# A change to a kernel

A Trainium2 kernel in Tile. Each change is traced through the code before it is run; then its result is given, and at the end why.

## The inputs

From the reference program:

~~~python
D_MODEL = 1024
BATCH = 1
SEQ = 1024
DEPTH = 1
HEAD_DIM = 64
D_MIX = D_MODEL
DIFF_HEADS = (3 * D_MIX) // (8 * HEAD_DIM)
DIFF_DV = HEAD_DIM
DIFF_DK = HEAD_DIM // 2
DSA_HEADS = (3 * D_MIX) // (8 * HEAD_DIM)
DSA_DH = HEAD_DIM
DSA_LATENT = 2 * HEAD_DIM
N_IDX_HEADS = 8
D_IDX = 64
DSA_TOPK_MAX = 256
RET_HEADS = D_MIX // HEAD_DIM - DIFF_HEADS - DSA_HEADS
RET_DK = HEAD_DIM
RET_DV = HEAD_DIM
RET_CHUNK = 128
Q_BLOCK = 128
ROPE_BASE = 10000.0
NORM_EPS = 1e-6
NEG = -1e30
IDX_SCALE = (N_IDX_HEADS ** -0.5) * (D_IDX ** -0.5)
IN_SIZES = (
    DIFF_HEADS * 2 * DIFF_DK,
    DIFF_HEADS * 2 * DIFF_DK,
    DIFF_HEADS * DIFF_DV,
    DSA_HEADS * DSA_DH,
    DSA_LATENT,
    N_IDX_HEADS * D_IDX,
    D_IDX,
    N_IDX_HEADS,
    RET_HEADS * RET_DK,
    RET_HEADS * RET_DK,
    RET_HEADS * RET_DV,
    D_MIX,
)
IN_COLS = sum(IN_SIZES)
kernel_name = "hymba_style_diff_dsa_retention_trunk"
_drawn_inputs = setup_inputs
def setup_inputs(seed: int = 0) -> dict:
    key = jax.random.key(seed)
    ks = jax.random.split(key, 11)
    f32 = jnp.float32
    x = jax.random.normal(ks[0], (BATCH, SEQ, D_MODEL), f32)
    attn_norm = 1.0 + 0.02 * jax.random.normal(ks[1], (DEPTH, D_MODEL), f32)
    w_in = jax.random.normal(ks[2], (DEPTH, D_MODEL, IN_COLS), f32) * D_MODEL ** -0.5
    diff_lambda = 0.1 * jax.random.normal(ks[3], (DEPTH, 4, DIFF_DK), f32)
    diff_norm = 1.0 + 0.02 * jax.random.normal(ks[4], (DEPTH, DIFF_DV), f32)
    kv_norm = 1.0 + 0.02 * jax.random.normal(ks[5], (DEPTH, DSA_LATENT), f32)
    w_uk = jax.random.normal(ks[6], (DEPTH, DSA_HEADS, DSA_DH, DSA_LATENT), f32) * DSA_LATENT ** -0.5
    w_uv = jax.random.normal(ks[7], (DEPTH, DSA_HEADS, DSA_LATENT, DSA_DH), f32) * DSA_LATENT ** -0.5
    ret_norm = 1.0 + 0.02 * jax.random.normal(ks[8], (DEPTH, RET_DV), f32)
    w_out = jax.random.normal(ks[9], (DEPTH, D_MIX, D_MODEL), f32) * (D_MIX ** -0.5) * (2 * DEPTH) ** -0.5
    final_norm = 1.0 + 0.02 * jax.random.normal(ks[10], (D_MODEL,), f32)
    return {"x": x, "attn_norm": attn_norm, "w_in": w_in, "diff_lambda": diff_lambda,
            "diff_norm": diff_norm, "kv_norm": kv_norm, "w_uk": w_uk, "w_uv": w_uv,
            "ret_norm": ret_norm, "w_out": w_out, "final_norm": final_norm}
def setup_inputs(seed=0):
    import zlib
    import numpy as np
    out = dict(_drawn_inputs(seed))
    spreads = {}
    factors = {'attn_norm': 4.254,
     'diff_lambda': 3.831,
     'diff_norm': 8.0,
     'kv_norm': 8.0,
     'ret_norm': 8.0,
     'final_norm': 2.922}
    for name, (base, spread) in spreads.items():
        noise = np.random.default_rng([zlib.crc32(name.encode()), seed]).standard_normal(out[name].shape)
        drawn = base * np.exp(spread * noise) if base else spread * noise
        out[name] = __import__('jax').numpy.asarray(drawn.astype(out[name].dtype))
    for name, factor in factors.items():
        out[name] = (out[name] * factor).astype(out[name].dtype)
    return out
~~~

## The kernel

This version passes the check below.

~~~python
import math
from contextlib import ExitStack
import numpy as np
import concourse.bass as bass
import concourse.tile as tile
from concourse import mybir
from concourse.masks import make_identity
F = mybir.dt.float32
FR = mybir.dt.float32r
BF = mybir.dt.bfloat16
I32 = mybir.dt.int32
AF = mybir.ActivationFunctionType
OP = mybir.AluOpType
PSUM = bass.MemoryType.PSUM
S = 1024
D = 1024
NB = 8
KC = 8
TOPK = 256
NEG = -1e30
EPS = 1e-6
LAM_INIT = 0.8 - 0.6 * math.exp(-0.3 * 0)
IDX_SCALE = (8 ** -0.5) * (64 ** -0.5)
C_DQ, C_DK, C_DV, C_SQ, C_CKV, C_IQ, C_IK, C_RQ, C_RK, C_RV, C_G = (
    0, 384, 768, 1152, 1536, 1664, 2176, 2248, 2504, 2760, 3016)
WA = 384 + 72
C_R = (C_RQ, C_RK, C_RV)
K = {'mk': 'up ky', 'mp': 's2 g5 g4', 'rt': ('hl', 'pq'), 's0': ('gg', 'gg', 'ag', 'gg', 'vg', 'gg', 'vg', 'vg'), 'xp': 2, 'bufs': (8, 3, 3, 5, 3, 4, 1), 'pp': (7,), 'rot': 0, 'order': 'g0 g1 k1 q1 k2', 'order2': 'q2 g2 rq g6 s0 ck g7 s1 M g3 rv rk | ', 'wd': 36, 'wt': 13, 'wg': 119, 'gw': 56, 'rw': 26, 'rx': 132, 'pw': 40, 'ow': 84, 'nf': 2, 'ev': 200, 'late': 8, 'de': ('aa', 'aa', 'aa'), 'da': 'ax', 'gd': (7, 4, 2), 'hlp': 'sqkk', 'tkp': '', 'vt': 'v', 'rs': 'x', 'nv': 1, 'dn': 'v', 'ws': 'gg', 'oe': ('av', 'gg'), 'one': 0, 'idx': (42, 40), 'iqs': 'iq2 iq3 q0 k0'}
NST, NP, NPQ, NW, NHL, NHALF, NY = K["bufs"]
def _tables():
    inv = (np.float32(10000.0) ** (-np.arange(32, dtype=np.float32) / np.float32(32))).astype(np.float32)
    ang = (np.arange(S, dtype=np.float32)[:, None] * inv[None, :]).astype(np.float32)
    trig = np.concatenate([np.cos(ang.astype(np.float64)), np.sin(ang.astype(np.float64))], 1)
    lg = np.log(1.0 - 2.0 ** (-5.0 - np.arange(4.0)))
    p = np.arange(S, dtype=np.float64)[:, None] + 1.0
    decay = np.concatenate([np.exp(p * lg), np.exp(-p * lg) * 64 ** -0.5], 1)
    return trig.astype(np.float32), decay.astype(np.float32)
def mix(*streams):
    live = [[g, float(total), 0.0] for g, total in streams]
    while live:
        s = min(live, key=lambda v: v[2] / v[1])
        try:
            c = next(s[0])
            s[2] += c
            yield c
        except StopIteration:
            live.remove(s)
def interleave(*streams):
    for _ in mix(*streams):
        pass
def drain(*gens):
    for g in gens:
        for _ in g:
            pass
class Trunk:
    def __init__(self, ctx, tc, ins, out):
        self.tc, self.nc = tc, tc.nc
        self.i, self.out = ins, out
        self.sb = ctx.enter_context(tc.tile_pool(name="sb", bufs=1))
        self.ps = ctx.enter_context(tc.tile_pool(name="ps", bufs=1, space=PSUM))
        self.dr = ctx.enter_context(tc.tile_pool(name="dr", bufs=1, space=bass.MemoryType.DRAM))
        self.n = 0
        self.late = []
        self.qd, self.gd, self.rt = {}, {}, {}
        self.yo = {c: self.dram(f"yo{c}", [128, S]) for c in (0, 1, 2)}
        self.gr = self.dram("gr", [2, 128, S])
        self.gd[6], self.gd[7] = self.gr[0], self.gr[1]
        self.yd = [self.dram(f"yd{j}", [8, 128, 512]) for j in range(2)]
    def name(self, base):
        self.n += 1
        return f"{base}{self.n}"
    def slot(self, base, shape, dt=F):
        return self.sb.tile(shape, dt, name=self.name(base), tag="st", bufs=NST)
    def ptile(self, n):
        return self.sb.tile([128, n], F, name=self.name("pp"), tag="p", bufs=NP)
    def half(self, base, shape=(128, 512), dt=F):
        return self.sb.tile(list(shape), dt, name=self.name(base), tag="h", bufs=NHALF)
    def dram(self, base, shape, dt=F):
        return self.dr.tile(shape, dt, name=base, tag=base)
    def const(self, base, shape, dt=F):
        return self.sb.tile(shape, dt, name=base, tag=base)
    def pS(self):
        return self.ps.tile([128, 1024], F, name=self.name("pS"), tag="S", bufs=2)
    def pB(self, shape=(128, 512)):
        return self.ps.tile(list(shape), F, name=self.name("pB"), tag="B", bufs=2)
    def pG(self, shape=(128, 512)):
        return self.ps.tile(list(shape), F, name=self.name("pG"), tag="G", bufs=2)
    def cp(self, eng, out, in_):
        if eng == "a":
            self.nc.scalar.activation(out, in_, AF.Copy)
        elif eng == "x":
            self.nc.any.tensor_copy(out=out, in_=in_)
        elif eng == "v":
            self.nc.vector.tensor_copy(out, in_)
        else:
            self.nc.gpsimd.tensor_scalar(out, in_, 1.0, 0.0, op0=OP.mult, op1=OP.add)
    def split(self, hi, lo, src, e1="a", e2="v"):
        self.cp(e1, hi, src)
        (self.nc.vector if e2 == "v" else self.nc.gpsimd).tensor_tensor(lo, src, hi.bitcast(F), OP.subtract)
    def mv(self, out, in_):
        self.nc.sync.dma_start(out.bitcast(F), in_.bitcast(F))
    def mm3(self, ps, wh, wl, xh, xl, start, stop):
        mm = self.nc.tensor.matmul
        mm(ps, wh, xh, start=start, stop=False)
        mm(ps, wh, xl, start=False, stop=False)
        mm(ps, wl, xh, start=False, stop=stop)
    def setup(self):
        nc, i = self.nc, self.i
        nc.scalar.preload_act_table_set("natural_log_exp_and_others")
        self.ident = self.const("ident", [128, 128])
        make_identity(nc, self.ident)
        self.gb = self.ptile(1024)
        nc.scalar.dma_start(self.gb, bass.AP(tensor=i["attn_norm"].tensor, offset=i["attn_norm"].offset,
                                             ap=[[0, 128], [1, 1024]]))
        self.x = {}
        for b in range(NB):
            self.x[b] = self.slot("x", [128, 1024])
            nc.sync.dma_start(self.x[b], i["x"][0, b * 128:(b + 1) * 128, :])
            if b == K["xp"] - 1:
                self.wide()
        self.uh = self.sb.tile([128, KC, S], FR, name="uh", tag="uh")
        self.ul = self.sb.tile([128, KC, S], FR, name="ul", tag="ul")
        self.cb = self.const("cb", [128, 1024], BF)
        nc.gpsimd.memset(self.cb, 0.0)
        nc.gpsimd.affine_select(out=self.cb[:, 896:], in_=self.cb[:, 896:], compare_op=OP.is_ge, fill=NEG,
                                base=0, pattern=[[-1, 128]], channel_multiplier=1)
        self.ct = self.const("ct", [128, 128])
        nc.vector.memset(self.ct, 1.0)
        self.bd = self.const("bd", [128, 128])
        nc.vector.memset(self.bd, 0.0)
        for a in range(2):
            nc.vector.memset(self.bd[a * 64:(a + 1) * 64, a * 64:(a + 1) * 64], 1.0)
    def setup_late(self):
        nc, i = self.nc, self.i
        def ld(out, in_):
            self.tc.keep_in_program_order(nc.sync.dma_start(out, in_))
        self.g2 = {}
        for key in ("diff_norm", "ret_norm"):
            t = self.const("c_" + key, [128, 1])
            for a in range(2):
                ld(t[a * 64:(a + 1) * 64, :], i[key].rearrange("o p -> p o"))
            self.g2[key] = t
        nc.vector.tensor_scalar(self.g2["diff_norm"], self.g2["diff_norm"], 1.0 - LAM_INIT, None, op0=OP.mult)
        self.kvg = self.const("kvg", [128, 1])
        ld(self.kvg, i["kv_norm"].rearrange("o p -> p o"))
        dl = self.half("dl", [128, 4, 32])
        ld(dl, bass.AP(tensor=i["diff_lambda"].tensor, offset=i["diff_lambda"].offset,
                       ap=[[0, 128], [32, 4], [1, 32]]))
        pr = self.half("pr", [128, 2, 32])
        nc.vector.tensor_tensor(pr, dl[:, 0:4:2, :], dl[:, 1:4:2, :], OP.mult)
        e = self.const("lam2", [128, 2])
        nc.vector.tensor_reduce(e, pr, axis=mybir.AxisListType.X, op=OP.add)
        nc.scalar.activation(e, e, AF.Exp)
        self.nlam = self.const("nlam", [128, 1])
        nc.vector.tensor_tensor(self.nlam, e[:, 1:2], e[:, 0:1], OP.subtract)
        nc.vector.tensor_scalar(self.nlam, self.nlam, -LAM_INIT, None, op0=OP.add)
        m1 = self.sb.tile([128, NB, 72], F, name="trigdec", tag="m1")
        self.trig, self.dec = m1[:, :, 0:64], m1[:, :, 64:72]
        ld(self.trig, i["trig"].rearrange("(b p) c -> p b c", p=128))
        ld(self.dec, i["decay"].rearrange("(b p) c -> p b c", p=128))
    def rstd_small(self, ss, n, tag):
        nc = self.nc
        w = ss.shape[1]
        t = self.sb.tile([128, 3, w], F, name=self.name("rs"), tag=tag, bufs=2)
        v, r, q = (t[:, j] for j in range(3))
        nc.vector.tensor_scalar(v, ss, 1.0 / n, EPS, op0=OP.mult, op1=OP.add)
        nc.scalar.activation(r, v, AF.Ln)
        nc.scalar.activation(r, r, AF.Exp, scale=-0.5)
        nc.vector.scalar_tensor_tensor(q, r, v, r, op0=OP.mult, op1=OP.mult)
        nc.vector.tensor_scalar(q, q, -0.5, 1.5, op0=OP.mult, op1=OP.add)
        nc.vector.tensor_tensor(r, r, q, OP.mult)
        return r
    def prep_a(self, b):
        nc = self.nc
        xt = self.x[b]
        junk = self.half("junk", [128, 1024], BF)
        ss = self.sb.tile([128, 1], F, name=self.name("ss"), tag="ss", bufs=2)
        nc.scalar.activation(junk, xt, AF.Square, accum_out=ss)
        r = self.rstd_small(ss, D, "rs1")
        nc.vector.scalar_tensor_tensor(xt, xt, r, self.gb, op0=OP.mult, op1=OP.mult)
    def prep_b(self, b):
        nc = self.nc
        xt = self.x.pop(b)
        p = self.pS()
        for k in range(KC):
            nc.tensor.transpose(p[:, k * 128:(k + 1) * 128], xt[:, k * 128:(k + 1) * 128], self.ident)
        pv = p.rearrange("p (k s) -> p k s", k=KC)
        sl = slice(b * 128, (b + 1) * 128)
        self.split(self.uh[:, :, sl], self.ul[:, :, sl], pv)
    def wtile(self, base, shape, dt=FR):
        return self.sb.tile([128] + shape, dt, name=self.name(base), tag="w", bufs=NW)
    def rtile(self, shape):
        return self.sb.tile([128] + shape, F, name=self.name("wr"), tag="wr", bufs=2)
    def wide(self):
        raws = []
        for k0 in range(0, KC, 2):
            tag, bufs = ("pq", NPQ) if k0 < 2 * NPQ else ("hl", NHL)
            raw = self.sb.tile([128, 2, WA], F, name=self.name("wr"), tag=tag, bufs=bufs)
            for a, b, c in ((0, 384, C_DV), (384, WA, C_IK)):
                self.nc.sync.dma_start(raw[:, :, a:b], self.i["w_in"][
                    0, k0 * 128:(k0 + 2) * 128, c:c + b - a].rearrange("(k p) c -> p k c", p=128))
            raws.append(raw)
        self.dvw = raws
    def wsplit(self, c0, w):
        hs, ls = [], []
        if w == WA:
            big = [self.sb.tile([128, 4, w], FR, name=self.name("wb"), tag="pt", bufs=2) for _ in range(2)]
            big += [self.sb.tile([128, 2, w], FR, name=self.name("wb"), tag="hl", bufs=NHL) for _ in range(2)]
            big += [self.wtile("wb", [2, w]) for _ in range(2)]
            hs = [big[k // 4][:, k % 4] for k in range(KC)]
            ls = [big[2 + k // 2][:, k % 2] for k in range(KC)]
            for k in range(KC):
                self.split(hs[k], ls[k], self.dvw[k // 2][:, k % 2], *K["s0"][k])
            return hs, ls
        n = 1024 // w
        for k0 in range(0, KC, n):
            h, l = (self.wtile("w" + x, [n, w]) for x in "hl")
            for j in range(0, n, n // 2):
                raw = self.rtile([n // 2, w])
                self.nc.sync.dma_start(raw, self.i["w_in"][0, (k0 + j) * 128:(k0 + j + n // 2) * 128,
                                                           c0:c0 + w].rearrange("(k p) c -> p k c", p=128))
                self.split(h[:, j:j + n // 2], l[:, j:j + n // 2], raw, *K["ws"])
            hs += [h[:, j] for j in range(n)]
            ls += [l[:, j] for j in range(n)]
        return hs, ls
    def evict(self, evac, *args):
        with self.tc.high_priority(offset=K["ev"]):
            evac(*args)
    def gemm(self, unit):
        kind, c0, width, evac = unit
        hs, ls = self.wsplit(c0, width)
        mm = self.nc.tensor.matmul
        for j in range(2 if kind == "b" else NB):
            n = 512 if kind == "b" else 128
            ps = self.pG((128, 512 if kind == "b" else width))
            sl = slice(j * n, (j + 1) * n)
            for k in range(KC):
                uh, ul = self.uh[:, k, sl], self.ul[:, k, sl]
                if kind == "b":
                    self.mm3(ps, hs[k], ls[k], uh, ul, k == 0, k == KC - 1)
                else:
                    mm(ps, uh, hs[k], start=k == 0, stop=False)
                    mm(ps, uh, ls[k], start=False, stop=False)
                    mm(ps, ul, hs[k], start=False, stop=k == KC - 1)
                if k == KC - 1:
                    self.evict(evac, j, ps)
                yield 0.64 if kind == "b" else 0.32 * width / 256
    def to_dram(self, key, n=2):
        r = 128 // n
        d = self.qd[key] = self.dram("q" + key, [n, 2, r, S])
        def evac(half, ps):
            sl = slice(half * 512, half * 512 + 512)
            t = self.sb.tile([128, 2, 512], FR, name=self.name("hl"), tag="hl", bufs=NHL)
            if key[:2] in K["hlp"]:
                nc = self.nc
                f, lo, hi = t[:, 1].bitcast(F), t[:, 1], t[:, 0]
                nc.scalar.activation(f, ps, AF.Copy)
                self.cp("g", hi, f)
                nc.gpsimd.tensor_tensor(lo, f, hi.bitcast(F), OP.subtract)
            else:
                self.split(t[:, 0], t[:, 1], ps)
            for g in range(n):
                self.nc.sync.dma_start(d[g][:, :, sl].rearrange("c p s -> p c s"), t[g * r:(g + 1) * r].bitcast(F))
        return evac
    def stack(self, key, g, order, c0=0, c1=S, q=None):
        n, _, r, _ = self.qd[key].shape
        if q is None:
            q = self.slot("st", [128, S], FR)
        d = self.qd[key][g]
        o = 0
        while o < len(order):
            two = order[o:o + 2] == "hl"
            src = d.rearrange("c p s -> (c p) s") if two else d["hl".index(order[o])]
            w = 2 if two else 1
            self.nc.sync.dma_start(q[o * r:(o + w) * r, c0:c1].bitcast(F), src[:, c0:c1])
            o += w
        return q
    def idx_scores(self, t):
        nc = self.nc
        if t == 0:
            self.sc, self.sct = {}, {}
            for grp in ((7,), (6,), (5,), (4, 2), (3,)):
                n = sum(128 * (b + 1) for b in grp)
                t_ = self.slot("sc", [128, 1024]) if grp != (3,) else self.const("sc3", [128, 512])
                self.sct[grp[0]] = t_
                o = 0
                for b in grp:
                    self.sc[b] = t_[:, o:o + 128 * (b + 1)]
                    o += 128 * (b + 1)
        for a in range(2):
            h = 2 * t + a
            q2 = self.stack(f"iq{t}", a, "hl")
            for b in range(NB - 1, 1, -1):
                n = 128 * (b + 1)
                p = self.pS()
                for c in range(0, n, 512):
                    e = min(n, c + 512)
                    qb = q2[:, b * 128:(b + 1) * 128]
                    nc.tensor.matmul(p[:, c:e], qb, self.kkh[:, c:e], start=True, stop=False)
                    nc.tensor.matmul(p[:, c:e], qb, self.kkl[:, c:e], start=False, stop=True)
                rel = self.ptile(n)
                nc.scalar.activation(rel, p[:, :n], AF.Relu)
                acc, iw = self.sc[b], self.iw[:, b, h:h + 1]
                if h == 0:
                    nc.vector.tensor_scalar(acc, rel, iw, None, op0=OP.mult)
                else:
                    nc.vector.scalar_tensor_tensor(acc, rel, iw, acc, op0=OP.mult, op1=OP.add)
                if h == 7:
                    nc.vector.tensor_tensor(acc[:, n - 128:], acc[:, n - 128:], self.cb[:, 896:], OP.add)
                yield n / 1024 * 1.2
    def topk(self):
        nc = self.nc
        gd = K["gd"]
        ga = tuple(b for b in range(7, 1, -1) if b not in gd)
        nv = {b: 128 * (b + 1) for b in range(2, NB)}
        sc = self.sc
        jv = self.sb.tile([128, 1024], BF, name="jv", tag="jv", bufs=1)
        ja = self.const("ja", [128, 1024], mybir.dt.int8)
        hb = self.sb.tile([128, 1024], BF, name="hb", tag="hb", bufs=1)
        nc.gpsimd.tensor_scalar(hb, sc[7].bitcast(BF)[:, 1::2], 1.0, 0.0, op0=OP.mult, op1=OP.add)
        cols = {b: j for j, b in enumerate(gd + ga)}
        nd_, nc_ = len(gd), len(cols)
        thr = self.const("thr", [128, nc_])
        for b, j in cols.items():
            nc.vector.memset(thr[:, j:j + 1], nv[b] - TOPK + 0.5 if b in gd else float(nv[b] - 2 * TOPK + 1))
        c = self.const("tk_c", [128, nc_], I32)
        m = self.const("tk_m", [128, nc_], I32)
        cnt = self.const("tk_n", [128, nc_])
        def count(b, t, op, bit=0):
            j = cols[b]
            nc.vector.tensor_scalar(jv[:, :nv[b]], hb if b == 7 and bit >= 16 else sc[b], t, 0.0, op0=op, op1=OP.add,
                                    accum_out=cnt[:, j:j + 1])
        def cut(b):
            return c[:, cols[b]:cols[b] + 1].bitcast(F)
        for b in gd + ga:
            count(b, 0.0, OP.is_ge)
            yield 0.8
        nc.vector.tensor_scalar(m, cnt, float(TOPK), -1.0, op0=OP.is_lt, op1=OP.mult)
        nc.vector.tensor_scalar(c, m, 1 << 30, None, op0=OP.bitwise_xor)
        for bit in range(30, -1, -1):
            nxt = (1 << bit) >> 1
            for b in ga:
                nc.scalar.activation(ja[:, :nv[b]], sc[b], AF.Sign, bias=cut(b), scale=-1.0,
                                     accum_out=cnt[:, cols[b]:cols[b] + 1])
            yield 0.8
            for b in gd:
                count(b, cut(b), OP.is_lt, bit)
            nc.vector.tensor_tensor(cnt, cnt, thr, OP.is_gt)
            nc.vector.tensor_scalar(m, cnt, float(1 << bit), float(nxt), op0=OP.mult, op1=OP.add)
            nc.vector.tensor_tensor(c, m, c, OP.bitwise_xor)
            yield 1.6
        w = self.const("tk_w", [128, 2, len(ga)])
        for b in ga:
            count(b, cut(b), OP.is_gt)
        cf = c[:, nd_:].bitcast(F)
        nc.vector.scalar_tensor_tensor(w[:, 0], cf, -1.0, cf, op0=OP.mult, op1=OP.max)
        nc.vector.tensor_scalar(w[:, 1], cnt[:, nd_:], float(TOPK), 2.0 ** -24 * (1 + 2.0 ** -10), op0=OP.is_ge,
                                op1=OP.mult)
        nc.vector.tensor_tensor(w[:, 0], w[:, 0], w[:, 1], OP.mult)
        nc.vector.tensor_tensor(cf, cf, w[:, 0], OP.add)
        yield 2.4
        A, C, T3 = (self.sct[b].bitcast(BF) for b in (7, 5, 3))
        self.bias = {0: self.cb[:, 896:], 1: self.cb[:, 768:], 7: A[:, :1024], 6: A[:, 1024:1920], 5: C[:, :768],
                     4: C[:, 768:1408], 3: T3[:, :512], 2: T3[:, 512:896]}
        self.cut = cut
    def ties(self, blocks):
        nc = self.nc
        for b in blocks:
            n, T = 128 * (b + 1), self.cut(b)
            sg = self.sb.tile([128, 1024], BF, name=self.name("sg"), tag="jv", bufs=1)[:, :n]
            eq = self.sb.tile([128, 1024], BF, name=self.name("eq"), tag="hb", bufs=1)[:, :n]
            pre = self.sc[b]
            nd = self.sb.tile([128, 1], F, name=self.name("nd"), tag="nd", bufs=2)
            nc.scalar.activation(sg, pre, AF.Sign, bias=T, scale=-1.0, accum_out=nd)
            nc.vector.tensor_scalar(eq, sg, 0.0, 1.0, op0=OP.is_equal, op1=OP.mult)
            nc.vector.tensor_tensor_scan(pre, eq, eq, 0.0, OP.add, OP.bypass)
            nc.vector.tensor_scalar(nd, nd, pre[:, n - 1:n], 0.5, op0=OP.add, op1=OP.mult)
            nc.vector.tensor_scalar(nd, nd, TOPK - n / 2.0, None, op0=OP.add)
            nc.vector.scalar_tensor_tensor(eq, pre, nd, sg, op0=OP.is_gt, op1=OP.add)
            nc.vector.tensor_scalar(self.bias[b], eq, 0.5, NEG, op0=OP.is_gt, op1=OP.mult)
            yield n / 1024 * 5
    def pair(self, tag, bufs):
        t = self.sb.tile([128, 2, 512], F, name=self.name(tag), tag=tag, bufs=bufs)
        return t[:, 0], t[:, 1]
    def rms_cs(self, y, tmp, p, gain, ones):
        nc = self.nc
        sq, v, r = tmp
        nc.scalar.activation(sq, y, AF.Square)
        nc.tensor.matmul(p, ones, sq, start=True, stop=True)
        nc.vector.tensor_scalar(v, p, 1.0 / (64 if ones is self.bd else 128), EPS, op0=OP.mult, op1=OP.add)
        nc.scalar.activation(r, v, AF.Ln)
        nc.scalar.activation(r, r, AF.Exp, scale=-0.5)
        nc.gpsimd.tensor_tensor(sq, r, r, OP.mult)
        nc.gpsimd.tensor_tensor(sq, sq, v, OP.mult)
        nc.gpsimd.tensor_scalar(sq, sq, -0.5, 1.5, op0=OP.mult, op1=OP.add)
        nc.vector.scalar_tensor_tensor(y, y, gain, r, op0=OP.mult, op1=OP.mult)
        nc.vector.tensor_tensor(y, y, sq, OP.mult)
    def raw_store(self, c, a, g, o):
        t = self.sb.tile([128, 128], F, name=self.name("yo"), tag="yo", bufs=NY)
        self.cp(K["rs"], t, o)
        for u in range(2):
            q = (2 * g + u) * 128
            self.nc.sync.dma_start(self.yo[c][a * 64:(a + 1) * 64, q:q + 128], t[u * 64:(u + 1) * 64])
    def finish(self, c, half, gain, bufs, p):
        nc = self.nc
        y, g, v, r = bufs
        hs = slice(half * 512, half * 512 + 512)
        nc.sync.dma_start(y, self.yo[c][:, hs])
        self.rms_cs(y, (g, v, r), p, self.g2[gain], self.bd)
        nc.sync.dma_start(v, self.gd[c][:, hs])
        nc.gpsimd.tensor_tensor(y, y, v, OP.mult)
        nc.sync.dma_start(self.yd[half][c], y)
    def ret_evac(self, key):
        nc = self.nc
        x = "qkv".index(key)
        if not hasattr(self, "rd"):
            self.rd = self.dram("rd", [128, NB, 3, 256])
        def evac(b, ps):
            t = self.sb.tile([128, 1024], F, name=self.name("rt"), tag="hl", bufs=NHL)
            dst = t[:, 512:768]
            if key == "v":
                nc.scalar.activation(dst, ps, AF.Copy)
            else:
                t12 = t[:, 0:512].rearrange("p (x h a c) -> p x h a c", x=2, h=4, a=2)
                t1, t2 = t12[:, 0], t12[:, 1]
                eng = nc.vector
                eng = nc.vector
                if K["rot"]:
                    nc.scalar.activation(t[:, 768:1024], ps, AF.Copy)
                    ps, eng = t[:, 768:1024], nc.gpsimd
                pv = ps.rearrange("p (h a c) -> p h a c", h=4, a=2)
                cs = self.trig[:, b, 0:32][:, None, None, :].to_broadcast([128, 4, 2, 32])
                sn = self.trig[:, b, 32:64][:, None, None, :].to_broadcast([128, 4, 2, 32])
                eng.tensor_tensor(t1, pv, cs, OP.mult)
                eng.tensor_tensor(t2, pv, sn, OP.mult)
                dv = dst.rearrange("p (h a c) -> p h a c", h=4, a=2)
                nc.gpsimd.tensor_tensor(dv[:, :, 0], t1[:, :, 0], t2[:, :, 1], OP.subtract)
                nc.gpsimd.tensor_tensor(dv[:, :, 1], t2[:, :, 0], t1[:, :, 1], OP.add)
                sc = self.dec[:, b, 4 * x:4 * x + 4][:, :, None].to_broadcast([128, 4, 64])
                d3 = dst.rearrange("p (h c) -> p h c", h=4)
                nc.gpsimd.tensor_tensor(d3, d3, sc, OP.mult)
            nc.sync.dma_start(self.rd[:, b, x], dst)
        return evac
    def retention(self, half):
        nc = self.nc
        if not half:
            nc.gpsimd.affine_select(out=self.ct, in_=self.ct, compare_op=OP.is_ge, fill=0.0,
                                    base=0, pattern=[[1, 128]], channel_multiplier=-1)
            self.rst = self.sb.tile([128, 2, 128], F, name="rst", tag="rst")
        st = self.rst
        def rt(tag):
            return self.sb.tile([128, 1024], F, name=self.name("rt"), tag=tag, bufs=NPQ if tag == "pq" else NHL)
        for b in range(half * 4, half * 4 + 4):
            A, Bt = (rt(t) for t in K["rt"])
            nc.sync.dma_start(A[:, 0:768].rearrange("p (x c) -> p x c", x=3), self.rd[:, b])
            q, k, v = (A[:, x * 256:(x + 1) * 256] for x in range(3))
            kv = A[:, 768:1024].rearrange("p (a s) -> p a s", a=2)
            qkt = Bt[:, 0:512].rearrange("p (a s) -> p a s", a=4)
            at = Bt[:, 512:1024].rearrange("p (c a s) -> p c a s", c=2, a=2)
            p = self.pG((128, 4, 128))
            for a in range(2):
                nc.tensor.transpose(p[:, a], q[:, a * 128:(a + 1) * 128], self.ident)
                nc.tensor.transpose(p[:, 2 + a], k[:, a * 128:(a + 1) * 128], self.ident)
            nc.scalar.activation(qkt, p, AF.Copy)
            nc.sync.dma_start(A[:, 0:256].rearrange("p (c s) -> p c s", c=2),
                              self.gr[:, :, b * 128:(b + 1) * 128].rearrange("c p s -> p c s"))
            yield 1.0
            pa = [self.pG((128, 4, 128)) for _ in range(2)]
            for h in range(4):
                r = slice(64 * (h % 2), 64 * (h % 2) + 64)
                nc.tensor.matmul(pa[h % 2][:, h // 2], qkt[r, 2 + h // 2], qkt[r, h // 2], start=True, stop=True)
            for c in range(2):
                nc.vector.tensor_tensor(at[:, c], pa[c][:, 0:2], self.ct[:, None, :].to_broadcast([128, 2, 128]),
                                        OP.mult)
            if b < NB - 1:
                for a in range(2):
                    nc.tensor.matmul(pa[0][:, 2 + a], k[:, a * 128:(a + 1) * 128], v[:, a * 128:(a + 1) * 128],
                                     start=True, stop=True)
                nc.vector.tensor_tensor(kv, pa[0][:, 2:4], self.bd[:, None, :].to_broadcast([128, 2, 128]), OP.mult)
            yield 1.0
            po = self.pG((128, 2, 128))
            for a in range(2):
                for c in range(2):
                    h = 2 * a + c
                    nc.tensor.matmul(po[c * 64:(c + 1) * 64, a], v[:, h * 64:(h + 1) * 64], at[:, c, a],
                                     start=True, stop=not b)
                if b:
                    nc.tensor.matmul(po[:, a], st[:, a], qkt[:, a], start=False, stop=True)
            y, sq, v, r = (Bt[:, 256 * j:256 * j + 256] for j in range(4))
            nc.scalar.activation(y.rearrange("p (a s) -> p a s", a=2), po, AF.Copy)
            if b == 0:
                nc.gpsimd.tensor_copy(st, kv)
            elif b < NB - 1:
                nc.gpsimd.tensor_tensor(st, st, kv, OP.add)
            yield 1.0
            self.rms_cs(y, (sq, v, r), self.pG((128, 256)), self.g2["ret_norm"], self.bd)
            nc.gpsimd.tensor_tensor(y, y, A[:, 0:256], OP.mult)
            o = b % 4 * 128
            nc.sync.dma_start(self.yd[half][6:8, :, o:o + 128].rearrange("c p s -> p c s"),
                              y.rearrange("p (c s) -> p c s", c=2))
            yield 1.0
    def dv_evac(self):
        nc = self.nc
        self.v = self.sb.tile([128, NB, 384], F, name=self.name("v"), tag="v")
        self.iw = self.const("iw", [128, NB, 8])
        self.kkh, self.kkl = self.slot("kkh", [128, S], FR), self.slot("kkl", [128, S], FR)
        kt = self.half("kt", [128, NB, 64])
        def evac(b, ps):
            nc.scalar.activation(self.v[:, b, :], ps[:, 0:384], AF.Copy)
            nc.scalar.activation(kt[:, b], ps[:, 384:448], AF.Copy)
            nc.vector.tensor_scalar(self.iw[:, b], ps[:, 448:456], IDX_SCALE, None, op0=OP.mult)
            if b % 4 == 3:
                sl = slice(b * 128 - 384, b * 128 + 128)
                p = self.pB()
                for j in range(4):
                    nc.tensor.transpose(p[0:64, j * 128:(j + 1) * 128], kt[:, b - 3 + j], self.ident)
                self.split(self.kkh[0:64, sl], self.kkl[0:64, sl], p[0:64])
            if b == NB - 1:
                self.mv(self.kkh[64:128], self.kkh[0:64])
                self.mv(self.kkl[64:128], self.kkl[0:64])
        return evac
    def attend(self, pair, stages, GB=2, groups=(3, 2, 1, 0)):
        nc = self.nc
        steps = [(a, g, i) for a in range(2) for g in groups
                 for i in range(g * GB, g * GB + GB)]
        head, scores, soft, comb = stages
        pts, val = {}, {}
        W = GB * 128
        N = len(steps)
        hd = {}
        for t in range(N + 2):
            if t < N:
                a, g, i = steps[t]
                if a not in hd:
                    hd[a] = head(a)
                val[t] = scores(hd[a], i)
            if t >= 2:
                a, g, i = steps[t - 2]
                pr = val.pop(t - 2)
                if (g, a) not in pts:
                    pts[g, a] = self.sb.tile([128, NB, W], F, name=self.name("pt"), tag="pt", bufs=2)
                pt = pts[g, a]
                qo = (i - g * GB) * 128
                for k0 in range(0, i + 1, 4):
                    nk = min(4, i + 1 - k0)
                    p = self.pB((128, 4, 128))
                    for k in range(nk):
                        nc.tensor.transpose(p[:, k], pr[:, (k0 + k) * 128:(k0 + k + 1) * 128], self.ident)
                    self.cp(self.evac_eng[k0 // 4], pt[:, k0:k0 + nk, qo:qo + 128], p[:, :nk])
            if 0 <= t - 1 < N:
                val[t - 1] = comb(val[t - 1])
            if t < N:
                val[t] = soft(steps[t][2], val[t])
            if t >= 2 and steps[t - 2][2] % GB == GB - 1:
                a, g, i = steps[t - 2]
                o = self.pB((128, 128))
                h = 2 * pair + a
                vals = [self.v[:, k, h * 64:(h + 1) * 64] for k in range(i + 1)]
                with self.tc.manual_schedule(engines={mybir.EngineType.PE}):
                    for k in (i, *range(i)):
                        for u in (1, 0):
                            if k < i or u:
                                self.last = nc.tensor.matmul(
                                    o[u * 64:(u + 1) * 64], vals[k], pts[g, a][:, k, u * 128:(u + 1) * 128],
                                    start=k == (i if u else 0), stop=k == i - 1, skip_group_check=True)
                yield 0.5, (a, g, o)
            yield (steps[min(t, N - 1)][2] + 1) / 4.5, None
    def diff(self, pair):
        nc = self.nc
        sc = 32 ** -0.5
        def head(a):
            return [(self.stack(f"dq{pair}", 2 * a + c, "hlhl"), self.stack(f"dk{pair}", 2 * a + c, "hllh"))
                    for c in range(2)]
        def scores(st, i):
            n = 128 * (i + 1)
            ps = []
            for c in range(2):
                sq, sk = st[c]
                if c == 0 or n > 512 or not K["one"]:
                    p = self.pS()
                elif c:
                    p = p[:, 512:]
                for c0 in range(0, n, 512):
                    e = min(n, c0 + 512)
                    nc.tensor.matmul(p[:, c0:e], sq[:, i * 128:(i + 1) * 128], sk[:, c0:e],
                                     start=True, stop=True)
                ps.append(p)
            return ps
        def soft(i, ps):
            n = 128 * (i + 1)
            P = []
            mx = self.sb.tile([128, 4], F, name=self.name("mx"), tag="mx", bufs=6)
            for c in range(2):
                t = self.ptile(n) if c else self.sb.tile([128, 1024], F, name=self.name("pq"), tag="pq", bufs=NPQ)[:, :n]
                nc.vector.tensor_tensor_reduce(t, ps[c][:, :n], self.cb[:, 1024 - n:], -sc, 3e38, OP.add, OP.min,
                                               mx[:, c:c + 1])
                nc.scalar.activation(t, t, AF.Exp, bias=mx[:, c:c + 1], scale=-1.0, accum_out=mx[:, 2 + c:3 + c])
                P.append(t)
            return P, mx
        def comb(v):
            P, mx = v
            if K["nv"] == 0:
                nc.vector.reciprocal(mx[:, 0:2], mx[:, 2:4])
                nc.vector.scalar_tensor_tensor(mx[:, 1:2], mx[:, 1:2], self.nlam, mx[:, 2:3], op0=OP.mult, op1=OP.mult)
                nc.vector.scalar_tensor_tensor(P[1], P[1], mx[:, 1:2], P[0], op0=OP.mult, op1=OP.add)
                nc.gpsimd.tensor_scalar(P[1], P[1], mx[:, 0:1], 1.0, op0=OP.mult, op1=OP.mult)
            else:
                nc.vector.reciprocal(mx[:, 2:3], mx[:, 2:3])
                nc.gpsimd.tensor_scalar(P[0], P[0], mx[:, 2:3], 1.0, op0=OP.mult, op1=OP.mult)
                nc.vector.reciprocal(mx[:, 3:4], mx[:, 3:4])
                nc.vector.tensor_scalar(mx[:, 3:4], mx[:, 3:4], self.nlam, None, op0=OP.mult)
                nc.vector.scalar_tensor_tensor(P[1], P[1], mx[:, 3:4], P[0], op0=OP.mult, op1=OP.add)
            return P[1]
        GB = 2
        self.evac_eng = K["de"][pair]
        for cost, ev in self.attend(pair, (head, scores, soft, comb), GB):
            if ev:
                a, g, o = ev
                self.raw_store(pair, a, g, o)
                if a == 1 and g % 2 == 0:
                    self.late.append([K["late"], pair, g // 2])
            self.tick()
            yield cost
    def tick(self, n=1):
        for e in self.late:
            e[0] -= n
        while self.late and self.late[0][0] <= 0:
            _, pair, half = self.late.pop(0)
            self.finish(pair, half, "diff_norm", [self.half("f") for _ in range(4)], self.pB())
    def dsa(self, pair, half):
        nc = self.nc
        def head(a):
            e = half * 512 + 512
            kk = [None, None]
            if not half:
                t = self.slot("st", [128, 2, 512], FR)
                kk = [t[:, j] for j in range(2)]
            return [self.stack(f"sq{pair}", a, "hl", e - 512, e)] + [self.stack(f"kk{pair}", a, o, 0, e, k)
                                                                     for o, k in zip(("hl", "lh"), kk)]
        def scores(st, i):
            q2, kh, kl = st
            n = 128 * (i + 1)
            p = self.pS()
            qb = q2[:, i * 128:(i + 1) * 128]
            for c0 in range(0, n, 512):
                e = min(n, c0 + 512)
                nc.tensor.matmul(p[:, c0:e], qb, kh[:, c0:e], start=True, stop=False)
                nc.tensor.matmul(p[:, c0:e], qb, kl[:, c0:e], start=False, stop=True)
            return p
        def soft(i, p):
            n = 128 * (i + 1)
            mx = self.sb.tile([128, 4], F, name=self.name("mx"), tag="mx", bufs=6)
            t = self.ptile(n)
            nc.vector.tensor_tensor_reduce(t, p[:, :n], self.bias[i], -0.125, 3e38, OP.add, OP.min, mx[:, 0:1])
            nc.scalar.activation(t, t, AF.Exp, bias=mx[:, 0:1], scale=-1.0, accum_out=mx[:, 1:2])
            return t, mx
        def comb(v):
            t, mx = v
            nc.vector.reciprocal(mx[:, 1:2], mx[:, 1:2])
            if K["dn"] == "v":
                nc.vector.tensor_scalar(t, t, mx[:, 1:2], None, op0=OP.mult)
            else:
                nc.gpsimd.tensor_scalar(t, t, mx[:, 1:2], 1.0, op0=OP.mult, op1=OP.mult)
            return t
        GB = 2
        gt = {}
        self.evac_eng = K["da"]
        for cost, ev in self.attend(pair, (head, scores, soft, comb), GB, (half * 2 + 1, half * 2)):
            if ev:
                a, g, o = ev
                r = slice(a * 64, (a + 1) * 64)
                def halves(d):
                    return d.rearrange("p (g u s) -> u p g s", g=2, u=2)
                if g % 2:
                    gt[a] = self.sb.tile([128, 2, 128], F, name=self.name("gt"), tag="h", bufs=NHALF)
                    src = halves(self.gd[3 + pair][r, half * 512:half * 512 + 512])
                    for u in range(2):
                        nc.sync.dma_start(gt[a][u * 64:(u + 1) * 64], src[u])
                y = gt[a][:, g % 2]
                nc.vector.tensor_tensor(y, o, y, OP.mult)
                if g % 2 == 0 or (half, pair) == (1, 2):
                    dst = halves(self.yd[half][3 + pair][r])
                    s = slice(g % 2, 1 + g % 2) if (half, pair) == (1, 2) else slice(0, 2)
                    for u in range(2):
                        nc.sync.dma_start(dst[u][:, s], gt[a][u * 64:(u + 1) * 64, s])
            self.tick()
            yield cost
    def ckv_evac(self):
        nc = self.nc
        self.ckh, self.ckl = (self.sb.tile([128, S], FR, name=self.name("ck"), tag="w", bufs=NW) for _ in range(2))
        def evac(half, ps):
            sl = slice(half * 512, half * 512 + 512)
            (ck, sq), (v, r) = self.pair("hl", NHL), self.pair("hl", NHL)
            nc.scalar.activation(ck, ps, AF.Copy)
            self.rms_cs(ck, (sq, v, r), self.pG(), self.kvg, self.ct)
            self.split(self.ckh[:, sl], self.ckl[:, sl], ck)
        return evac
    def kv_keys(self):
        nc, i = self.nc, self.i
        uk = self.wtile("uk", [2, 3, 128])
        raw = self.rtile([3, 128])
        nc.sync.dma_start(raw, i["w_uk_t"])
        self.split(uk[:, 0], uk[:, 1], raw, "g", "g")
        for pair in range(3):
            ev = self.to_dram(f"kk{pair}")
            for half in range(2):
                p = self.pG()
                sl = slice(half * 512, half * 512 + 512)
                self.mm3(p, uk[:, 0, pair], uk[:, 1, pair], self.ckh[:, sl], self.ckl[:, sl], True, True)
                ev(half, p)
                yield 0.7
    def kv_up(self):
        nc, i = self.nc, self.i
        uv = self.wtile("uv", [2, 384])
        raw = self.rtile([384])
        nc.sync.dma_start(raw, i["w_uv_t"])
        self.split(uv[:, 0], uv[:, 1], raw, "g", "g")
        d = self.vd = self.dram("vd", [128, NB, 384])
        for b in range(0, NB, 2):
            t = self.sb.tile([128, 2, 384], F, name=self.name("vt"), tag="hl", bufs=NHL)
            for j in range(2):
                sl = slice((b + j) * 128, (b + j + 1) * 128)
                p = self.pG((128, 384))
                self.mm3(p, self.ckh[:, sl], self.ckl[:, sl], uv[:, 0], uv[:, 1], True, True)
                self.cp(K["vt"][b // 2 % len(K["vt"])], t[:, j], p)
            nc.sync.dma_start(d[:, b:b + 2], t)
            yield 1.0
    def v_load(self):
        self.v = self.sb.tile([128, NB, 384], F, name=self.name("v"), tag="v")
        self.nc.sync.dma_start(self.v, self.vd)
    def gate_evac(self, c):
        nc = self.nc
        if c < 6:
            self.gd[c] = self.dram(f"gd{c}", [128, S])
        d = self.gd[c]
        def evac(half, ps):
            t = self.sb.tile([128, 2, 512], F, name=self.name("gt"), tag="hl", bufs=NHL)
            e, y = t[:, 0], t[:, 1]
            nc.scalar.activation(e, ps, AF.Exp, scale=-1.0)
            nc.scalar.activation(e, e, AF.Ln, bias=1.0)
            nc.scalar.activation(e, e, AF.Exp, scale=-1.0)
            nc.vector.tensor_tensor(y, ps, e, OP.mult)
            nc.sync.dma_start(d[:, half * 512:half * 512 + 512], y)
        return evac
    def run(self):
        nc = self.nc
        self.setup()
        def unit(t):
            x, n = t[0], t[1:]
            if t == "M":
                g = mix((units(K["mk"]), 8.2), (units(K["mp"]), 10.2 * len(K["mp"].split())))
            elif t == "ck":
                g = self.gemm(("b", C_CKV, 128, self.lazy2(self.ckv_evac)))
            elif t == "ky":
                g = self.kv_keys()
            elif t == "up":
                g = self.kv_up()
            elif t[:2] == "iq":
                g = self.gemm(("b", C_IQ + 128 * int(t[2]), 128, self.to_dram(t)))
            elif x == "r":
                g = self.gemm(("a", C_R["qkv".index(n)], 256, self.ret_evac(n)))
            elif x == "g":
                g = self.gemm(("b", C_G + 128 * int(n), 128, self.gate_evac(int(n))))
            else:
                c, key, m = {"q": (C_DQ, "dq", 4), "k": (C_DK, "dk", 4), "s": (C_SQ, "sq", 2)}[x]
                g = self.gemm(("b", c + 128 * int(n), 128, self.to_dram(key + n, m)))
            yield from g
        def seq(*gs):
            for g in gs:
                yield from g
        def units(s):
            return seq(*(unit(t) for t in s.split()))
        for b in range(NB):
            self.prep_a(b)
            self.prep_b(b)
        drain(self.gemm(("a", C_DV, WA, self.dv_evac())))
        with self.tc.manual_schedule(engines={mybir.EngineType.PE}):
            drain(units("iq0 iq1"))
            interleave((seq(*(self.idx_scores(t) for t in range(4))), K["idx"][0]), (units(K["iqs"]), K["idx"][1]))
        self.setup_late()
        interleave((seq(*(self.diff(p) for p in range(3))), K["wd"]),
                   (seq(self.topk(), self.ties((3, 2))), K["wt"]),
                   (units(K["order"] + " " + K["order2"].split("|")[0]), K["wg"]))
        self.v_load()
        interleave((seq(*(self.dsa(p, 0) for p in range(3))), 100), (self.ties((7, 6, 5, 4)), 110),
                   (seq(units(K["order2"].split("|")[1]), mix((self.retention(0), K["rw"]),
                                (seq(self.out_weights(), self.project(K["pp"], 0)), K["ow"]))), K["gw"]))
        interleave((seq(*(self.dsa(p, 1) for p in range(3))), 100),
                   (mix((self.retention(1), K["rx"]), (self.project(range(K["nf"])), 100)), K["pw"]))
        drain(self.project(range(K["nf"], 3)))
        with self.tc.issue_after(self.last.ins):
            drain(self.project([3]))
        drain(self.project(range(NB - 1, 3, -1)))
    def lazy2(self, make):
        b2 = {}
        def evac(half, ps):
            if half == 0:
                b2["e"] = make()
            b2["e"](half, ps)
        return evac
    def out_weights(self):
        nc, i = self.nc, self.i
        self.woh = self.sb.tile([128, KC, D], FR, name="woh", tag="uh")
        self.wol = self.sb.tile([128, KC, D], FR, name="wol", tag="ul")
        for k in range(KC):
            for c, e in zip((slice(0, 512), slice(512, D)), K["oe"]):
                raw = self.rtile([512])
                nc.sync.dma_start(raw, i["w_out"][0, k * 128:(k + 1) * 128, c])
                self.split(self.woh[:, k, c], self.wol[:, k, c], raw, *e)
            yield 1.0
    def project(self, blocks, part=None):
        nc, i = self.nc, self.i
        woh, wol = self.woh, self.wol
        wt = lambda n, dt=F: self.sb.tile([128, D], dt, name=self.name(n), tag="w", bufs=NW)
        mm = nc.tensor.matmul
        if not hasattr(self, "fn"):
            fn = self.fn = wt("fn")
            self.tc.keep_in_program_order(nc.sync.dma_start(fn, bass.AP(
                tensor=i["final_norm"].tensor, offset=i["final_norm"].offset, ap=[[0, 128], [1, 1024]])))
            self.xd = {}
        for b in blocks:
            sl = slice(b * 128, (b + 1) * 128)
            c0, c1 = (0, 3) if part == 0 else (3, 8) if b in self.xd else (0, 8)
            yr = self.sb.tile([128, c1 - c0, 128], FR, name=self.name("yr"), tag="w", bufs=NW)
            o = b % 4 * 128
            nc.sync.dma_start(yr.bitcast(F), self.yd[b // 4][c0:c1, :, o:o + 128].rearrange("c p s -> p c s"))
            xt = wt("xr")
            if b in self.xd:
                nc.sync.dma_start(xt, self.xd[b])
            else:
                self.tc.keep_in_program_order(nc.sync.dma_start(xt, i["x"][0, sl, :]))
            yh = self.sb.tile([128, c1 - c0, 128], FR, name=self.name("yh"), tag="hl", bufs=NHL)
            self.split(yh, yr, yr.bitcast(F))
            if part != 0:
                z = self.half("z", [128, D], BF)
                ss = self.sb.tile([128, 4], F, name=self.name("ss"), tag="sp", bufs=2)
            for dh in range(2):
                ds = slice(dh * 512, dh * 512 + 512)
                p = self.pG()
                for k in range(c0, c1):
                    mm(p, yh[:, k - c0], woh[:, k, ds], start=k == c0, stop=False)
                    mm(p, yh[:, k - c0], wol[:, k, ds], start=False, stop=False)
                    mm(p, yr[:, k - c0], woh[:, k, ds], start=False, stop=k == c1 - 1)
                    if k == c1 - 1:
                        nc.vector.tensor_tensor(xt[:, ds], p, xt[:, ds], OP.add)
                        if part != 0:
                            nc.scalar.activation(z[:, ds], xt[:, ds], AF.Square, accum_out=ss[:, dh:dh + 1])
                            if dh == 0:
                                nc.vector.tensor_tensor(xt[:, ds], xt[:, ds], self.fn[:, ds], OP.mult)
                    yield 0.64
            if part == 0:
                d = self.xd[b] = self.dram(f"xd{b}", [128, D])
                nc.sync.dma_start(d, xt)
                continue
            nc.vector.tensor_tensor(ss[:, 2:3], ss[:, 0:1], ss[:, 1:2], OP.add)
            r = self.rstd_small(ss[:, 2:3], D, "rs1")
            nc.scalar.activation(xt[:, :512], xt[:, :512], AF.Copy, scale=r)
            nc.scalar.dma_start(self.out[0, sl, :512], xt[:, :512])
            nc.vector.scalar_tensor_tensor(xt[:, 512:], xt[:, 512:], r, self.fn[:, 512:], op0=OP.mult, op1=OP.mult)
            nc.sync.dma_start(self.out[0, sl, 512:], xt[:, 512:])
_INS = ["x", "attn_norm", "w_in", "diff_lambda", "diff_norm", "kv_norm", "ret_norm", "w_out", "final_norm"]
def kernel(**inputs):
    import concourse.bacc as bacc
    from concourse.bass_utils import run_bass_kernel_spmd
    nc = bacc.Bacc("TRN2", target_bir_lowering=False, num_devices=1)
    host = {k: np.ascontiguousarray(inputs[k]) for k in _INS}
    uk = np.asarray(inputs["w_uk"])[0].transpose(2, 0, 1)
    host["w_uk_t"] = np.ascontiguousarray(uk.reshape(128, 3, 128))
    host["w_uv_t"] = np.ascontiguousarray(np.asarray(inputs["w_uv"])[0].transpose(1, 0, 2).reshape(128, 384))
    host["trig"], host["decay"] = _tables()
    arrays, ins = {}, {}
    for k, a in host.items():
        arrays[f"in_{k}_dram"] = a
        ins[k] = nc.dram_tensor(f"in_{k}_dram", a.shape, mybir.dt.from_np(a.dtype), kind="ExternalInput").ap()
    out = nc.dram_tensor("out_0_dram", (1, S, D), F, kind="ExternalOutput").ap()
    with tile.TileContext(nc, schedule_with_timeline_sim=True) as tc:
        with ExitStack() as ctx:
            Trunk(ctx, tc, ins, out).run()
    r = run_bass_kernel_spmd(nc, [arrays], core_ids=[0])
    return r.results[0]["out_0_dram"]
~~~

## The check

Each version is built for the chip and then run in the instruction-level simulator with its race detector on. The run must end, and the outputs must be finite and agree with the reference within bounds. A version can fail by a data race, a semaphore race, a deadlock, NaN or inf, wrong values, a read of memory that it has not written, or a refusal by the build. The simulator fills memory that was never written with NaN and refuses most reads of bytes that still belong to an earlier tile. Tile gives a tile its slot at its first write; tiles of one tag take their slots in the order in which the code first writes them, while other ready work may be reordered; a deadlock over slots is found when the kernel is built.

## Change 1, to the kernel above

~~~diff
--- before.py
+++ after.py
@@ -1,5 +1,6 @@
 import math
 from contextlib import ExitStack
+from itertools import islice
 import numpy as np
 import concourse.bass as bass
 import concourse.tile as tile
@@ -25,7 +26,7 @@
     0, 384, 768, 1152, 1536, 1664, 2176, 2248, 2504, 2760, 3016)
 WA = 384 + 72
 C_R = (C_RQ, C_RK, C_RV)
-K = {'mk': 'up ky', 'mp': 's2 g5 g4', 'rt': ('hl', 'pq'), 's0': ('gg', 'gg', 'ag', 'gg', 'vg', 'gg', 'vg', 'vg'), 'xp': 2, 'bufs': (8, 3, 3, 5, 3, 4, 1), 'pp': (7,), 'rot': 0, 'order': 'g0 g1 k1 q1 k2', 'order2': 'q2 g2 rq g6 s0 ck g7 s1 M g3 rv rk | ', 'wd': 36, 'wt': 13, 'wg': 119, 'gw': 56, 'rw': 26, 'rx': 132, 'pw': 40, 'ow': 84, 'nf': 2, 'ev': 200, 'late': 8, 'de': ('aa', 'aa', 'aa'), 'da': 'ax', 'gd': (7, 4, 2), 'hlp': 'sqkk', 'tkp': '', 'vt': 'v', 'rs': 'x', 'nv': 1, 'dn': 'v', 'ws': 'gg', 'oe': ('av', 'gg'), 'one': 0, 'idx': (42, 40), 'iqs': 'iq2 iq3 q0 k0'}
+K = {'mk': 'up ky', 'mp': 's2 g5 g4', 'rt': ('hl', 'pq'), 's0': ('gg', 'gg', 'ag', 'gg', 'vg', 'gg', 'vg', 'vg'), 'xp': 2, 'bufs': (8, 3, 3, 5, 3, 4, 1), 'pp': (7,), 'rot': 0, 'order': 'g0 g1 k1 q1 k2', 'order2': 'q2 g2 rq g6 s0 ck g7 s1 M g3 rv rk | ', 'wd': 36, 'wt': 13, 'wg': 119, 'gw': 56, 'rw': 26, 'rx': 132, 'pw': 40, 'ow': 84, 'nf': 2, 'ev': 200, 'late': 8, 'de': ('aa', 'aa', 'aa'), 'da': 'ax', 'gd': (7, 4, 2), 'hlp': 'sqkk', 'tkp': '', 'vt': 'v', 'rs': 'x', 'nv': 1, 'dn': 'v', 'ws': 'gg', 'oe': ('av', 'gg'), 'one': 0, 'idx': (42, 30), 'iqs': 'iq2 iq3', 'tk0': (18, 21)}
 NST, NP, NPQ, NW, NHL, NHALF, NY = K["bufs"]
 def _tables():
     inv = (np.float32(10000.0) ** (-np.arange(32, dtype=np.float32) / np.float32(32))).astype(np.float32)
@@ -778,8 +779,10 @@
             drain(units("iq0 iq1"))
             interleave((seq(*(self.idx_scores(t) for t in range(4))), K["idx"][0]), (units(K["iqs"]), K["idx"][1]))
         self.setup_late()
+        tk = seq(self.topk(), self.ties((3, 2)))
+        interleave((islice(tk, K["tk0"][0]), K["tk0"][1]), (units("q0 k0"), 21))
         interleave((seq(*(self.diff(p) for p in range(3))), K["wd"]),
-                   (seq(self.topk(), self.ties((3, 2))), K["wt"]),
+                   (tk, K["wt"]),
                    (units(K["order"] + " " + K["order2"].split("|")[0]), K["wg"]))
         self.v_load()
         interleave((seq(*(self.dsa(p, 0) for p in range(3))), 100), (self.ties((7, 6, 5, 4)), 110),
~~~

### Trace

1. The hunks in order.
   - The import adds `islice`, which is host Python only.
   - In `K`, `'idx'` goes from (42, 40) to (42, 30), `'iqs'` loses `q0 k0`, and `'tk0': (18, 21)` is new. `bufs` is unchanged, so every tag keeps its slot count and no new tile shape appears.
   - In `run`, `tk = seq(self.topk(), self.ties((3, 2)))` is built once. 18 of its yields are mixed with `q0 k0`, and the rest goes to the diff interleave. This touches tags `w` (5), `wr` (2), `hl` (3), PSUM tag `G` (2), DRAM `qdq0`/`qdk0`, and topk's `jv`, `hb`, `ja`, `thr`, `tk_*`.

2. Does `idx_scores(t)` still find its `iq` data? `self.stack(f"iq{t}", a, "hl")` looks up `self.qd[key]`, and the DRAM writes must already have been emitted by the evac.
   - One head costs (3+4+5+6+7+8)/8 × 1.2 = 4.95, so one t costs 9.9.
   - One unit `iq2` costs 16 × 0.64 = 10.24.
   - t = 2 begins after idx cost 19.8, a ratio of 19.8/42 = 0.471. It resumes only once the other stream is at least at 0.471 × 30 = 14.1, and iq2's last evac is emitted before its final yield at 10.24.
   - iq2 is therefore complete.

3. t = 3 is the tighter case. It begins after 29.7, a ratio of 0.707, which requires 21.2 from the other stream. Both units total only 20.48, a ratio of 0.683. `min` therefore keeps choosing the unit stream until it raises StopIteration and is removed. Both of iq3's halves are written before head 6 stacks. iq0 and iq1 are drained beforehand by `drain(units("iq0 iq1"))`. The smaller weight 30 suits the shorter list.

4. Does `islice` lose or repeat a topk step? Trips 1 to 6 are the six sign counts in `for b in gd + ga`. Trips 7 to 18 are two yields for each of bits 30 to 25. After 18 items `islice` ends without pulling a nineteenth. `tk` stays suspended after bit 25's `nc.vector.tensor_tensor(c, m, c, OP.bitwise_xor)`. The later `next` enters bit 24 with `nxt = 1 << 23`, and `c`, `m`, `cnt` are intact as locals. The last trips and `ties` come from the same generator, which `interleave` exhausts before `v_load`. `self.bias` and `self.cut` are set before `ties((3, 2))` and before `dsa`.

5. Are topk's inputs final at its new position? It reads `self.sc[b]`, whose last write is at h == 7 (`acc[:, n - 128:]` plus `self.cb`). The whole idx interleave has been emitted by then, and Tile adds the waits. `sc[7].bitcast(BF)[:, 1::2]` for `hb` also follows it. topk came after idx and `setup_late` previously as well.

6. `diff(0)` reads `qd["dq0"]` and `qd["dk0"]`. The new interleave runs the `q0 k0` stream to exhaustion, so all four evacs are emitted before `head(0)`. In the three-way mix, diff (36) and units (119) keep their order against each other, because removing topk steps alters neither ratio. At diff pair 1, a cost near 22 gives 0.6, or about 70 of unit cost, past k1, q1, k2 and q2.

7. Could slots form a cycle now that `q0 k0` sits after `setup_late`?
   - `setup_late` takes `h` tiles `dl` and `pr`, consts, and `m1`. None is a `w`, `wr` or `hl` tile.
   - A unit holds two `w` tiles (h, l) of five, raws in `wr`, and evac tiles in `hl` freed by their stores.
   - topk takes no `w`, `hl` or `G`, and the units take no `jv` or `hb`. There is no cross wait.
   - `st` order is unchanged: kkh, kkl, the first query stack, four sc, the other query stacks, then diff's stacks. `q0 k0` never uses `st`.

8. `q0 k0` leave the PE `manual_schedule` block. Could the scheduler mix their accumulation groups? Each `pG()` is a whole 2 KiB bank (512 fp32), and two live tiles never share one, so a `start` clears only its own bank. The Trainium skill's PSUM page confines that clearing to the bank and quadrants written. The chain on one tile stays ordered by its write dependencies, as for `k1 q1` outside such a block.

9. Engine operands: `dq`/`dk` are not in `'sqkk'`, so evac takes `split` with ScalarE and VectorE reading PSUM. The `'gg'` weight split reads SBUF only on GpSimd. No new operand form appears.

10. Nothing open remains. The riskiest new access is head 6 stacking `iq3` under the smaller weight, closed by `min(live, key=lambda v: v[2] / v[1])` draining the units first. Next is the resumed `tk`, closed by `islice` stopping exactly at 18. The forecast is a pass.

Verdict before the run: it passes the check (chance of passing: 91 in 100).

### Result

The version passed the check. It also gave the right result on a Trainium2 chip.

## Why change 1 passed

A near version produced NaN or inf:

~~~text
NonfiniteError: qiq2_720 has 65536 nan elements, 50%
~~~

From that version to this one:

~~~diff
--- before.py
+++ after.py
@@ -27,5 +27,5 @@
 WA = 384 + 72
 C_R = (C_RQ, C_RK, C_RV)
-K = {'mk': 'up ky', 'mp': 's2 g5 g4', 'rt': ('hl', 'pq'), 's0': ('gg', 'gg', 'ag', 'gg', 'vg', 'gg', 'vg', 'vg'), 'xp': 2, 'bufs': (8, 3, 3, 5, 3, 4, 1), 'pp': (7,), 'rot': 0, 'order': 'g0 g1 k1 q1 k2', 'order2': 'q2 g2 rq g6 s0 ck g7 s1 M g3 rv rk | ', 'wd': 36, 'wt': 13, 'wg': 119, 'gw': 56, 'rw': 26, 'rx': 132, 'pw': 40, 'ow': 84, 'nf': 2, 'ev': 200, 'late': 8, 'de': ('aa', 'aa', 'aa'), 'da': 'ax', 'gd': (7, 4, 2), 'hlp': 'sqkk', 'tkp': '', 'vt': 'v', 'rs': 'x', 'nv': 1, 'dn': 'v', 'ws': 'gg', 'oe': ('av', 'gg'), 'one': 0, 'idx': (42, 20), 'iqs': 'iq2 iq3', 'tk0': (18, 21)}
+K = {'mk': 'up ky', 'mp': 's2 g5 g4', 'rt': ('hl', 'pq'), 's0': ('gg', 'gg', 'ag', 'gg', 'vg', 'gg', 'vg', 'vg'), 'xp': 2, 'bufs': (8, 3, 3, 5, 3, 4, 1), 'pp': (7,), 'rot': 0, 'order': 'g0 g1 k1 q1 k2', 'order2': 'q2 g2 rq g6 s0 ck g7 s1 M g3 rv rk | ', 'wd': 36, 'wt': 13, 'wg': 119, 'gw': 56, 'rw': 26, 'rx': 132, 'pw': 40, 'ow': 84, 'nf': 2, 'ev': 200, 'late': 8, 'de': ('aa', 'aa', 'aa'), 'da': 'ax', 'gd': (7, 4, 2), 'hlp': 'sqkk', 'tkp': '', 'vt': 'v', 'rs': 'x', 'nv': 1, 'dn': 'v', 'ws': 'gg', 'oe': ('av', 'gg'), 'one': 0, 'idx': (42, 30), 'iqs': 'iq2 iq3', 'tk0': (18, 21)}
 NST, NP, NPQ, NW, NHL, NHALF, NY = K["bufs"]
 def _tables():
~~~

It could most easily have broken where `idx_scores(t)` stacks `iq2` or `iq3` before the unit stream's evac has emitted the store. `mix` orders emission only by `v[2] / v[1]`, and Tile orders a read only after stores already traced.

One t costs 9.9, so t = 2 resumes at 19.8/42 = 0.471. The second half of `iq2` is emitted just before its sixteenth yield, at cost 10.24. With weight 20 the units need only 9.43. They stand at 9.6 after fifteen yields, a ratio of 0.48, so the stack is traced with half 1 still unstored.

That matches the message: `stack` reads `d = self.qd[key][g]`, which is 2 × 64 × 1024 = 131072 elements. Columns 512 to 1023 are half of them, 65536, "50%". With weight 20, t = 3 would also come too early (14.14 needed, `iq3` complete only near 20.48; not run).

`'idx': (42, 30)` moves the demand to 14.14 for t = 2, past 10.24. For t = 3 it is 21.21, above the whole stream's 20.48, so `min` drains both units first. The rule comes from the code's `mix` and `stack`; the message confirms the unwritten half.

The trace in hindsight. The forecast was right. Steps 2 and 3 decided it: their 0.471, 14.1, 0.707, 21.2 and 0.683 all recount, and the near run broke exactly in the quantity they compute.

Step 6 is false in "a cost near 22 gives 0.6": one diff pair costs 16 + 0.89 + 4 = 20.9, a ratio of 0.58, so about 69 of unit cost. The order there still holds, since `q2` is complete at 61.44.

The pass settles the slot question of step 7 for this build, and the split of `tk` by `islice` in step 4.

To carry over. When the weights or unit list of a cost-driven interleave change, recompute at each consumer's first read whether the producer's last store has already been emitted, because Tile adds no wait for a store traced later.
